# A change to a kernel

A Trainium2 kernel in Tile for eight cores. Each change is traced through the code before it is run; then its result is given, and at the end why.

## The inputs

From the reference program:

~~~python
D_MODEL = 1024
BATCH = 1
SEQ = 512
DEPTH = 2
CTX_LEN = 256
GRID_W = 64
N_EVEN = (DEPTH + 1) // 2
N_ODD = DEPTH // 2
EPS = 1e-6
RET_HEADS = 4
RET_HEAD_DIM = D_MODEL // 8
RET_W = RET_HEADS * RET_HEAD_DIM
RET_CHUNK = 128
ROPE_BASE = 10000.0
ROPE_PAIRS = (RET_HEAD_DIM // 8, 3 * RET_HEAD_DIM // 16, 3 * RET_HEAD_DIM // 16)
CONV_CH = D_MODEL // 2
CONV_K = 31
EVEN_IN = 4 * RET_W + 2 * CONV_CH
EVEN_MIX = RET_W + CONV_CH
POOL_CH = D_MODEL // 2
POOL_WINDOWS = (2, 4, 8, 16)
POOL_GROUPS = len(POOL_WINDOWS)
POOL_GC = POOL_CH // POOL_GROUPS
SG_CH = D_MODEL // 2
SG_GROUPS = 4
SG_GC = SG_CH // SG_GROUPS
SG_CHUNK = 128
ODD_IN = POOL_CH + 2 * SG_CH
ODD_MIX = POOL_CH + SG_CH
D_FF = ((8 * D_MODEL // 3 + 255) // 256) * 256
kernel_name = 'hybrid_retention_conformer_pool_gmlp_prefix_dit'
_first_inputs = setup_float32
_narrow_inputs = setup_float32
~~~

The reference program's inputs, by name, type and shape, before any split over the cores:

~~~text
x: bfloat16 [1, 512, 1024]
c: bfloat16 [1, 1024]
ctx: bfloat16 [1, 256, 1024]
c_ctx: bfloat16 [1024]
ada_w: bfloat16 [2, 1024, 6144]
ada_b: bfloat16 [2, 6144]
norm_w: bfloat16 [2, 2, 1024]
even_w_in: bfloat16 [1, 1024, 3072]
even_w_out: bfloat16 [1, 1024, 1024]
ret_decay_logit: bfloat16 [1, 2, 4]
conv_dw_w: bfloat16 [1, 31, 512]
conv_ln_w: bfloat16 [1, 512]
conv_ln_b: bfloat16 [1, 512]
odd_w_in: bfloat16 [1, 1024, 1536]
odd_w_out: bfloat16 [1, 1024, 1024]
pool_w: bfloat16 [1, 4, 128, 128]
pool_scale: bfloat16 [1, 512]
sg_ln_w: bfloat16 [1, 512]
sg_ln_b: bfloat16 [1, 512]
sg_w: bfloat16 [1, 4, 128, 128]
sg_b: bfloat16 [1, 4, 128]
ffn_w_gate: bfloat16 [2, 1024, 2816]
ffn_w_up: bfloat16 [2, 1024, 2816]
ffn_w_down: bfloat16 [2, 2816, 1024]
final_norm_w: bfloat16 [1024]
~~~

## The kernel

This version passes the check below. Parts that the changes do not touch are left out, as marked.

~~~python
import numpy as np
import ml_dtypes
import concourse.bass as bass
from concourse import mybir
BF = mybir.dt.bfloat16
F32 = mybir.dt.float32
AF = mybir.ActivationFunctionType
OP = mybir.AluOpType
G = [list(range(8))]
ALL = ("core_a", "core_b", "hbm")
EPS = 1e-6
POOL_WINDOWS = (2, 4, 8, 16)
def input_shard_spec():
    return {
        "ffn_w_gate": (None, None, ALL),
        "ffn_w_up": (None, None, ALL),
        "ffn_w_down": (None, ALL, None),
    }
def _rope_tables():
    l, lc = 512, 256
    pairs = (16, 24, 24)
    t = np.arange(l)
    xs = (np.full(l, float(lc)), (t // 64).astype(np.float64), (t % 64).astype(np.float64))
    cs = (np.arange(lc).astype(np.float64), np.zeros(lc), np.zeros(lc))
    def ang(ps):
        out = []
        for p, n in zip(ps, pairs):
            freq = 10000.0 ** (-np.arange(n) / n)
            out.append(p[:, None] * freq[None, :])
        return np.concatenate(out, axis=1)
# ... lines 31 to 35 left out
def _pool_tables():
    L = 512
    A = np.zeros((4, L, L))
# ... lines 39 to 48 left out
        g, sh = r // 2, r % 2
# ... lines 50 to 54 left out
def kernel(tc, ins, outs):
    nc = tc.nc
    V, A, GP, PE, SP = nc.vector, nc.scalar, nc.gpsimd, nc.tensor, nc.sync
# ... lines 58 to 72 left out
    ET = mybir.EngineType
# ... lines 74 to 79 left out
    ):
        cur = [P]
        def T(shape, dt, name):
            return cur[0].tile(shape, dt, name=name)
        def TP(shape, dt, name):
            return P.tile(shape, dt, name=name)
        pctr = [0]
        def PS(shape, dt=F32, b=None):
            if b is None:
                b = pctr[0] % 7
                pctr[0] += 1
            return PSP.tile(shape, dt, name="ps", tag=f"ps{b}")
        def bank(b=None):
            return PS([128, 512], b=b)
        def dep(i, on):
            tc.add_manual_dep(i.ins, on.ins.name, mybir.DependencyInfo(mybir.DependencyClass.Sync, mybir.DependencyReason.DATA), reason="dma order")
        bulk = []
        depth = [3]
        gate_on = [None]
        def bload(t, src):
            i = SP.dma_start(out=t, in_=src)
            if len(bulk) >= depth[0]:
                dep(i, bulk[-depth[0]])
            if gate_on[0] is not None:
                dep(i, gate_on[0])
                gate_on[0] = None
            bulk.append(i)
            return i
        def act(out, in_, func, **kw):
            return A.activation(out=out, in_=in_, func=func, **kw)
        def tt(out, a, b, op):
            return V.tensor_tensor(out=out, in0=a, in1=b, op=op)
        def ts(out, a, s1, op0, s2=None, op1=None):
            if op1 is None:
                return V.tensor_scalar(out=out, in0=a, scalar1=s1, scalar2=None, op0=op0)
            return V.tensor_scalar(out=out, in0=a, scalar1=s1, scalar2=s2, op0=op0, op1=op1)
        def stt(out, a, s1, b, op0, op1, **kw):
            return V.scalar_tensor_tensor(out=out, in0=a, scalar=s1, in1=b, op0=op0, op1=op1, **kw)
        LNEXP = "natural_log_exp_and_others"
# ... lines 119 to 128 left out
        ident = idp[:, 0, :]
# ... lines 130 to 140 left out
        ones = TP([128, 128], BF, "ones")
# ... lines 142 to 146 left out
        wbank = WPS.tile([128, 512], F32, name="wbank")
        def warm(n):
            for _ in range(n):
                PE.matmul(wbank[:], lhsT=ones[:], rhs=junk[:], start=True, stop=True)
        pid = nc.partition_id()
        hd = pid // 2
        sh = pid % 2
        ph = pid // 4
# ... lines 155 to 196 left out
        sgw = TP([128, 128], BF, "sgw")
        sgbr = TP([1, 128], BF, "sgbr")
        sglnb = TP([1, 128], BF, "sglnb")
        pown = TP([128, 2, 256], BF, "pown")
        phalo = TP([64, 256], BF, "phalo")
        plw = TP([128, 128], BF, "plw")
        def loads_tiny():
            SP.dma_start(out=sgbr[:], in_=ins["sg_b"][0][bass.ds(hd, 1), :])
            SP.dma_start(out=sglnb[:], in_=ins["sg_ln_b"][:, bass.ds(hd * 128, 128)])
            SP.dma_start(out=phalo[:], in_=halo_d[bass.ds(pid, 1)].rearrange("o p t -> (o p) t"))
            SP.dma_start(out=plw[:], in_=ins["pool_w"][0][bass.ds(hd, 1)].rearrange("o c d -> (o c) d"))
            bload(pown[:], own_d[bass.ds(pid, 1)].rearrange("o p b t -> (o p) b t"))
# ... lines 209 to 224 left out
        def loads_1b(a, b):
            for k in range(a, b, 2):
                bload(ada1[:, k:k + 2], adak[1][:, k:k + 2, bass.ds(pid * 768, 768)])
        def load_sgw():
            SP.dma_start(out=sgw[:], in_=ins["sg_w"][0][bass.ds(hd, 1)].rearrange("o q p -> (o q) p"))
        def load_ffn(i):
            wg_ = P.tile([128, 8, 352], BF, name=f"fwg{i}", tag="fwg")
            wu_ = P.tile([128, 8, 352], BF, name=f"fwu{i}", tag="fwu")
            wd_ = P.tile([128, 3, 1024], BF, name=f"fwd{i}", tag="fwd")
            for hf in range(2):
                for w_, nm in ((wg_, "ffn_w_gate"), (wu_, "ffn_w_up")):
                    bload(w_[:, 4 * hf:4 * hf + 4], ins[nm][i].rearrange("(k p) n -> p k n", p=128)[:, 4 * hf:4 * hf + 4])
            return wg_, wu_, wd_
        def load_down(i, wd_):
            bload(wd_[:, 0:2, :], ins["ffn_w_down"][i][0:256, :].rearrange("(k p) n -> p k n", p=128))
            bload(wd_[0:96, 2, :], ins["ffn_w_down"][i][256:352, :])
        def sigm(t, w):
            act(t, t, AF.Exp, scale=-1.0)
            act(t, t, AF.Ln, bias=w)
            act(t, t, AF.Exp, scale=-1.0)
# ... lines 245 to 249 left out
        V.tensor_copy(out=cs[:], in_=cps[:])
# ... lines 251 to 254 left out
        V.reciprocal(out=ce[:], in_=ce[:])
# ... lines 256 to 265 left out
        def sq_act(i):
            act(sqj[:], xt[:, i, :], AF.Square, accum_out=ssq[:, i:i + 1])
        def sq_dve(i):
            stt(sqv[:], xt[:, i, :], 1.0, xt[:, i, :], OP.mult, OP.mult, accum_out=ssq[:, i:i + 1])
        def rst_of(i):
            act(rst[:, i:i + 2], ssq[:, i:i + 2], AF.Ln, scale=1.0 / 1024, bias=epst[:])
            act(rst[:, i:i + 2], rst[:, i:i + 2], AF.Exp, scale=-0.5)
        def xnorm(i):
            ts(xn[:, i, :], xt[:, i, :], rst[:, i:i + 1], OP.mult)
# ... lines 275 to 284 left out
        V.tensor_copy(out=lgt[:], in_=lgb16[:])
# ... lines 286 to 298 left out
        V.tensor_copy(out=vA[:], in_=vAp[:])
# ... lines 300 to 309 left out
        ffn0 = load_ffn(0)
        with tc.collective(replica_groups=G, shared_outs=[modA[:]], sems=1) as cc:
            inc = cc.remote_dma_broadcast_einops(modA[:], modAs[:], remote_sem=cc.sems[0], repeat="R p j v -> S p R j v")
            cc.wait_inc(cc.sems[0], inc, acquire=[modA[:]])
        tpb = [PS([128, 2, 512], BF, b=3 + j) for j in range(4)]
        def xT(k, i):
            PE.transpose(tpb[k // 2][:, k % 2, 128 * i:128 * i + 128], xn[:, i, 128 * k:128 * k + 128], ident)
# ... lines 317 to 344 left out
        V.tensor_copy(out=cwT[:], in_=cwps[:])
# ... lines 346 to 359 left out
        def hqv(k):
            return hq[:, k, :, bass.ds(sh, 1), :].rearrange("p S o i -> p S (o i)")
        def v32(t):
            return t.rearrange("p (S i) -> p S i", i=32)
# ... lines 364 to 385 left out
        V.tensor_copy(out=U2[64:128, 14:526], in_=U2[0:64, 15:527])
# ... lines 387 to 408 left out
        def qtv(a):
            return ktv[:, a, :, bass.ds(sh, 1), :].rearrange("p S o i -> p S (o i)")
# ... lines 411 to 422 left out
        with tc.collective(replica_groups=G, shared_outs=[crecv[:]], sems=1) as cc:
            inc = cc.remote_dma_broadcast_einops(crecv[:], csend[:].rearrange("p (S t) -> p S t", t=32), remote_sem=cc.sems[0], rearrange="R p S t -> S p R t")
            cc.wait_inc(cc.sems[0], inc, acquire=[crecv[:]])
        for k in range(8):
            if k % 2 == 0:
# ... lines 428 to 430 left out
        def dview(j):
            src, s0 = (Ds, 384 - 128 * j) if j < 4 else (Dc, 128 - 128 * (j - 4))
            return src[:, s0:s0 + 512].rearrange("p (s u) -> p s u", u=64)[:, :, 0:32]
        vsb = T([128, 6, 128], BF, "vsb")
        ssb = T([128, 6, 256], BF, "ssb")
        def vmm(hf):
            vp_ = PS([128, 3, 128], b=5 if hf == 0 else 0)
            for i in range(3):
                for k in range(8):
                    c0 = (3 * hf + i) * 128
                    PE.matmul(vp_[:, i, :], lhsT=hT[:, k, c0:c0 + 128], rhs=wv[:, k, :], start=(k == 0), stop=(k == 7))
            return vp_
        def score(jj, b):
            sp_ = PS([128, 2, 256], b=b)
            for u in range(2):
                j = 2 * jj + u
                PE.matmul(sp_[:, u, :], lhsT=kro[:, 128 * j:128 * j + 128], rhs=qro[:], start=True, stop=True)
            return sp_
        def smul(jj, sp_):
            for u in range(2):
                j = 2 * jj + u
                tt(v32(ssb[:, j, :]), v32(sp_[:, u, :]), dview(j), OP.mult)
# ... lines 453 to 471 left out
        FB = [(0, 128), (128, 128), (256, 96)]
        def ffn_bias(l, wts, Bv):
            wg_, wu_, wd_ = wts
            bb = T([128, 8], BF, f"bb{l}")
            bs = TP([128, 6], F32, f"bs{l}")
            def prep():
                V.tensor_copy(out=bb[:], in_=Bv)
            def run():
                bps = PS([128, 6], b=2)
                for f, (f0, fn) in enumerate(FB):
                    for u, w in enumerate((wg_, wu_)):
                        for k in range(8):
                            PE.matmul(bps[0:fn, 2 * f + u:2 * f + u + 1], lhsT=w[:, k, f0:f0 + fn], rhs=bb[:, k:k + 1], start=(k == 0), stop=(k == 7))
                def fin():
                    V.tensor_copy(out=bs[:, 0:4], in_=bps[:, 0:4])
                    V.tensor_copy(out=bs[0:96, 4:6], in_=bps[0:96, 4:6])
                return fin
            return bs, prep, run
# ... lines 490 to 500 left out
        act(crs[:], cst2[:], AF.Ln, scale=1.0 / 512, bias=epst[:])
        act(crs[:], crs[:], AF.Exp, scale=-0.5)
        vBp = PS([128, 28], BF, b=5)
        PE.transpose(vBp[:], vecB[:], ident[0:28, 0:28])
        vB = TP([128, 28], F32, "vB")
        def mods_mm(name, w, nb, p_, ks, open_=False):
            for k in ks:
                for j in range(nb):
                    PE.matmul(p_[:, j:j + 1], lhsT=w[:, k, 128 * j:128 * j + 128], rhs=scT[:, k, 0:1], start=(k == 0 and j == 0), stop=(k == 7 and j == nb - 1), skip_group_check=True)
        def mods_add(name, p_, nb, vrow):
            s_ = T([128, nb], F32, name + "s")
            tt(s_[:], p_[:], vB[:, vrow:vrow + nb], OP.add)
            return s_
        def mods_ag(name, s_, nb):
            d_ = TP([128, 8, nb], F32, name)
            with tc.collective(replica_groups=G, shared_outs=[d_[:]], sems=1) as cc:
                inc = cc.remote_dma_broadcast_einops(d_[:], s_[:], remote_sem=cc.sems[0], repeat="R p j -> S p R j")
                cc.wait_inc(cc.sems[0], inc, acquire=[d_[:]])
            return d_[:].rearrange("p r j -> p (r j)")
        smul(2, s2_)
# ... lines 521 to 523 left out
        for j in range(6):
            PE.matmul(yps[:], lhsT=vsb[:, j, :], rhs=ssb[:, j, :], start=(j == 0), stop=(j == 5))
        V.tensor_copy(out=vB[:], in_=vBp[:])
        cpk = T([128, 4, 64], F32, "cpk")
        tt(gsl[:], gps, gz[:], OP.mult)
        for b in range(2):
            for sp in range(2):
                (V if b == 0 else GP).tensor_tensor(out=cpk[64 * b:64 * b + 64].rearrange("p c (t s) -> p c t s", s=2)[:, :, :, sp], in0=cce[64 * sp:64 * sp + 64].rearrange("p (c b) t -> p c b t", b=2)[:, :, b, :], in1=crs[64 * sp:64 * sp + 64].unsqueeze(1).to_broadcast([64, 4, 32]), op=OP.mult)
        sB = mods_add("modB", pB, 4, 2)
        mB = mods_ag("modB", sB, 4)
        csc = T([128, 4, 64], F32, "csc")
        csg = T([128, 4, 64], F32, "csg")
        ysq = T([128, 256], BF, "ysq")
        act(ysq[:], yps[:], AF.Square)
        for c in (2, 3):
            act(csc[:, c, :], cpk[:, c, :], AF.Identity, scale=vB[:, 12 + c:13 + c], bias=vB[:, 16 + c:17 + c])
        for c in (0, 1):
            ts(csc[:, c, :], cpk[:, c, :], vB[:, 12 + c:13 + c], OP.mult, vB[:, 16 + c:17 + c], OP.add)
        y2 = PS([128, 256], b=1)
        PE.matmul(y2[:], lhsT=ones[:], rhs=ysq[:], start=True, stop=True)
        yg = T([128, 256], F32, "yg")
        tt(yg[:], yps[:], gsl[:], OP.mult)
        ts(csg[:], csc[:], -40.0, OP.max)
        yr = T([128, 256], F32, "yr")
        act(yr[:], y2[:], AF.Ln, scale=1.0 / 128, bias=epst[:])
        act(csg[:], csg[:], AF.Exp, scale=-1.0)
        act(yr[:], yr[:], AF.Exp, scale=-0.5)
        rsend = T([128, 8, 32], BF, "rsend")
        ri = tt(rsend[:].rearrange("p S i -> p (S i)"), yg[:], yr[:], OP.mult)
        gate_on[0] = ri
        loads_1b(0, 6)
        def proj_first(w, rhs, ks, bks):
            ops_ = [PS([128, 4, 64], b=b) for b in bks]
            for n, k in enumerate(ks):
                for d in range(8):
                    PE.matmul(ops_[d // 4][:, d % 4, :], lhsT=w[:, k, 128 * d:128 * d + 128], rhs=rhs[:, k, :], start=(n == 0 and d % 4 == 0), stop=False, skip_group_check=True)
            return ops_
        mixT = T([128, 8, 64], BF, "mixT")
        rrecv = T([128, 8, 32], BF, "rrecv")
        with tc.collective(replica_groups=G, shared_outs=[rrecv[:]], sems=1) as cc:
            inc = cc.remote_dma_broadcast_einops(rrecv[:], rsend[:], remote_sem=cc.sems[0], rearrange="R p S t -> S p R t")
            cc.wait_inc(cc.sems[0], inc, acquire=[rrecv[:]])
        rrv = rrecv[:].rearrange("p (h s) i -> p h (s i)", s=2)
        act(csg[:], csg[:], AF.Ln, bias=onet[:])
        act(csg[:], csg[:], AF.Exp, scale=-1.0)
        tt(mixT[:, 4:8, :], csc[:], csg[:], OP.mult)
        xops = PS([128, 8, 64], BF, b=3)
        for k in range(8):
            PE.transpose(xops[:, k, :], xo[:, 128 * k:128 * k + 128], ident[0:64, 0:64])
        bs0, prep0, run0 = ffn_bias(0, ffn0, mB[:, 8:16])
        prep0()
        warm(2)
        x0 = TP([128, 8, 64], F32, "x0")
        act(x0[:], xops[:], AF.Copy)
        ops0 = proj_first(ewo, mixT, (4, 5, 6, 7), (0, 1))
        V.tensor_copy(out=mixT[:, 0:4, :], in_=rrv)
        def scale_vec(name, sc, nw):
            a = T([128, 8], F32, name)
            ts(a[:], sc, 1.0, OP.add)
            tt(a[:], a[:], nw, OP.mult)
            return a
        def bc(v, n, w=64):
            return v.unsqueeze(2).to_broadcast([128, n, w])
        def norm_begin(name, b):
            return PS([128, 65], b=b), P.tile([128, 8, 64], BF, name=name + "sq", tag="nsq")
        def norm_mm(st):
            for k in range(8):
                PE.matmul(st[0][:, 0:64], lhsT=ones[:], rhs=st[1][:, k, :], start=(k == 0), stop=(k == 7))
        def proj_second(name, ops_, w, rhs, ks, gate, xin, Av, b):
            x1 = TP([128, 8, 64], F32, name)
            xA = P.tile([128, 8, 64], BF, name=name + "A", tag="xA")
            st = norm_begin(name, b)
            for hh in range(2):
                for d in range(4 * hh, 4 * hh + 4):
                    for n, k in enumerate(ks):
                        PE.matmul(ops_[hh][:, d % 4, :], lhsT=w[:, k, 128 * d:128 * d + 128], rhs=rhs[:, k, :], start=False, stop=(n == 3 and d % 4 == 3), skip_group_check=True)
            for hh in range(2):
                a, b = 4 * hh, 4 * hh + 4
                for d in range(a, b):
                    stt(x1[:, d, :], ops_[hh][:, d % 4, :], gate[:, d:d + 1], xin[:, d, :], OP.mult, OP.add)
                tt(xA[:, a:b, :], x1[:, a:b, :], bc(Av[:, a:b], 4), OP.mult)
                act(st[1][:, a:b, :], x1[:, a:b, :], AF.Square)
            return x1, xA, st
        def ffn(l, hall, rall, bs, gate, wts, early, mid, inner, iouts):
            wg_, wu_, wd_ = wts
            rv = rall[:].rearrange("p r t -> p (r t)")
            if early is not None:
                early()
            warm(2)
            banks = [[bank(2 * f + u) for u in range(2)] for f in range(3)]
            for q in range(2):
                if q == 1 and mid is not None:
                    mid()
                for f, (f0, fn) in enumerate(FB):
                    for u, w in enumerate((wg_, wu_)):
                        for k in range(4 * q, 4 * q + 4):
                            PE.matmul(banks[f][u][0:fn, :], lhsT=w[:, k, f0:f0 + fn], rhs=hall[:, k].rearrange("p r t -> p (r t)"), start=(k == 0), stop=(k == 7))
            hid = cur[0].tile([128, 3, 512], BF, name=f"hid{l}", tag="hid")
            sl = cur[0].tile([128, 3, 512], BF, name=f"sl{l}", tag="sl")
            g1 = cur[0].tile([128, 3, 512], F32, name=f"g1{l}", tag="g1")
            u1 = cur[0].tile([128, 3, 512], F32, name=f"u1{l}", tag="u1")
            for f, (f0, fn) in enumerate(FB):
                tt(g1[0:fn, f, :], banks[f][0][0:fn, :], rv[0:fn], OP.mult)
                act(sl[0:fn, f, :], g1[0:fn, f, :], AF.Silu, bias=bs[0:fn, 2 * f:2 * f + 1])
                tt(u1[0:fn, f, :], banks[f][1][0:fn, :], rv[0:fn], OP.mult)
                stt(hid[0:fn, f, :], u1[0:fn, f, :], bs[0:fn, 2 * f + 1:2 * f + 2], sl[0:fn, f, :], OP.add, OP.mult)
            A.preload_act_table_set(LNEXP)
            rss = cur[0].tile([128, 8, 512], BF, name=f"rss{l}", tag="rss")
            PIECES = [(0, 2), (2, 4), (4, 6), (6, 7), (7, 8)]
            rsr = [cur[0].tile([128, 8, b - a, 64], BF, name=f"rsr{l}_{a}", tag=f"rsr{a}") for a, b in PIECES]
            dn = {}
            def d01(ds_):
                for d in ds_:
                    dn[d] = bank(d if d < 6 else d - 6)
                    for f in range(2):
                        PE.matmul(dn[d][:], lhsT=wd_[:, f, 128 * d:128 * d + 128], rhs=hid[:, f, :], start=(f == 0), stop=False)
            d01(range(0, 4))
            with tc.collective(replica_groups=G, shared_outs=[r[:] for r in rsr] + iouts, sems=11) as cc:
                for pc, (a, b) in enumerate(PIECES):
                    if pc > 1:
                        d01(range(a, b))
                    for d in range(a, b):
                        PE.matmul(dn[d][:], lhsT=wd_[0:96, 2, 128 * d:128 * d + 128], rhs=hid[0:96, 2, :], start=False, stop=True)
                    if b - a == 2:
                        act(rss[:, a, :], dn[a][:], AF.Copy, scale=gate[:, a:a + 1])
                        li = ts(rss[:, a + 1, :], dn[a + 1][:], gate[:, a + 1:a + 2], OP.mult)
                    elif a % 2 == 0:
                        act(rss[:, a, :], dn[a][:], AF.Copy, scale=gate[:, a:a + 1])
                    else:
                        li = ts(rss[:, a, :], dn[a][:], gate[:, a:a + 1], OP.mult)
                    inc = cc.remote_dma_broadcast_einops(rsr[pc][:], rss[:, a:b].rearrange("p d (S t) -> p d S t", t=64), remote_sem=cc.sems[pc], rearrange="R p d S t -> S p R d t")
                    cc.wait_inc(cc.sems[pc], inc, acquire=[rsr[pc][:]])
                inner(cc, PIECES, rsr, li)
        A01 = scale_vec("A01", mB[:, 16:24], vA[:, 8:16])
        x1, xA, st = proj_second("x1", ops0, ewo, mixT, (0, 1, 2, 3), mB[:, 0:8], x0, A01, 6)
        hall0 = TP([128, 8, 8, 64], BF, "hall")
        rall0 = TP([128, 8, 64], F32, "rall")
        rs0 = TP([128, 64], F32, "rs")
        def entry(xA, st, hall, rall, rs):
            warm(4)
            norm_mm(st)
            act(rs[:], st[0][:, 0:64], AF.Ln, scale=1.0 / 1024, bias=epst[:])
            ri_ = act(rs[:], rs[:], AF.Exp, scale=-0.5)
            A.preload_act_table_set("silu_and_others")
            with tc.collective(replica_groups=G, shared_outs=[hall[:], rall[:]], sems=3) as cc:
                for q in range(2):
                    inc = cc.remote_dma_broadcast_einops(hall[:, 4 * q:4 * q + 4], xA[:, 4 * q:4 * q + 4, :], remote_sem=cc.sems[q], repeat="R p k t -> S p k R t")
                    cc.wait_inc(cc.sems[q], inc, acquire=[hall[:, 4 * q:4 * q + 4]])
                inc = cc.remote_dma_broadcast_einops(rall[:], rs[:], remote_sem=cc.sems[2], repeat="R p t -> S p R t")
                cc.wait_inc(cc.sems[2], inc, acquire=[rall[:]])
            return ri_
        ri_ = entry(xA, st, hall0, rall0, rs0)
        fin0 = run0()
        pC = PS([128, 6], b=6)
        mods_mm("modC", ada1, 6, pC, range(0, 6), open_=True)
        fin0()
        epool.__exit__(None, None, None)
        lpool = tc.sbuf_pool(name="late", bufs=1, reuse_waits="tile")
        cur[0] = lpool.__enter__()
        owi = T([128, 8, 3, 128], BF, "owi")
        owo = T([128, 8, 1024], BF, "owo")
        owik = ins["odd_w_in"][0].rearrange("(k p) n -> p k n", p=128)
        owok = ins["odd_w_out"][0].rearrange("(k p) n -> p k n", p=128)
        def loads_2():
            for j, jj in enumerate((0, 2, 1)):
                bload(owi[:, :, j, :], owik[:, :, bass.ds(hd * 128 + 512 * jj, 128)])
        def loads_3():
            for k in (0, 2, 4, 6):
                bload(owo[:, k:k + 2, :], owok[:, k:k + 2, :])
        bbm = T([128, 8], BF, "bbm")
        bbw = T([128, 8, 128], BF, "bbw")
        A10 = T([128, 8], F32, "A10")
        A11 = T([128, 8], F32, "A11")
        x1A = T([128, 8, 64], F32, "x1A")
        mC = TP([128, 8, 6], F32, "modC")[:].rearrange("p r j -> p (r j)")
        wT = TP([128, 128], BF, "wT")
        mixs = TP([128, 2, 8, 64], BF, "mixs")
        GP.memset(mixs[:], 0.0)
        def mid0():
            mods_mm("modC", ada1, 6, pC, range(6, 8))
            sC = mods_add("modC", pC, 6, 6)
            mCt = mC.rearrange("p (r j) -> p r j", j=6)
            with tc.collective(replica_groups=G, shared_outs=[mCt], sems=1) as cc:
                inc = cc.remote_dma_broadcast_einops(mCt, sC[:], remote_sem=cc.sems[0], repeat="R p j -> S p R j")
                cc.wait_inc(cc.sems[0], inc, acquire=[mCt])
            GP.tensor_copy(out=bbm[:], in_=mC[:, 0:8])
            GP.tensor_copy(out=bbw[:], in_=mC[:, 0:8].unsqueeze(2).to_broadcast([128, 8, 128]))
            for a_, i_, v_ in ((A10, 8, 16), (A11, 32, 24)):
                GP.tensor_scalar(out=a_[:], in0=mC[:, i_:i_ + 8], scalar1=1.0, scalar2=None, op0=OP.add)
                GP.tensor_tensor(out=a_[:], in0=a_[:], in1=vA[:, v_:v_ + 8], op=OP.mult)
            GP.tensor_tensor(out=x1A[:], in0=x1[:], in1=bc(A10, 8), op=OP.mult)
        gate_on[0] = ri_
        depth[0] = 3
        loads_1b(6, 8)
        load_down(0, ffn0[2])
        load_sgw()
        loads_2()
        loads_tiny()
        loads_3()
        x2 = TP([128, 8, 64], F32, "x2")
        h1 = P.tile([128, 8, 64], BF, name="h1", tag="xA")
        nsq2 = T([128, 8, 2, 64], BF, "nsq2")
        rsx = T([128, 65], F32, "rsx")
        rsl = T([128, 65], F32, "rsl")
        rsall = T([128, 8, 65], F32, "rsall")
        bib = T([128, 257], F32, "bib")
        rws = T([1, 128], BF, "rws")
        tm = {}
        def inner0(cc, PCS, rsr, li):
            pre = PS([128, 512], b=6)
            for k in range(8):
                PE.matmul(pre[:, 0:256], lhsT=bbw[:, k, :], rhs=owi[:, k, 0:2, :], start=(k == 0), stop=(k == 7))
            for k in range(8):
                PE.matmul(pre[:, 256:257], lhsT=owi[:, k, 2, :], rhs=bbm[:, k:k + 1], start=(k == 0), stop=(k == 7))
            wtp = PS([128, 128], BF, b=2)
            PE.transpose(wtp[:], sgw[:], ident)
            act(bib[:], pre[:, 0:257], AF.Copy)
            act(wT[:], wtp[:], AF.Copy)
            st = PS([128, 65], b=6)
            sem = 5
            for pc, (a, b) in enumerate(PCS):
                sb_ = PS([128, b - a, 64], b=(3, 4, 5, 2, 3)[pc])
                for r in range(8):
                    PE.matmul(sb_[:], lhsT=ident, rhs=rsr[pc][:, r], start=(r == 0), stop=(r == 7))
                for d in range(a, b):
                    stt(h1[:, d, :], sb_[:, d - a, :], A10[:, d:d + 1], x1A[:, d, :], OP.mult, OP.add)
                inc = cc.remote_dma_broadcast_einops(hall0[:, a:b], h1[:, a:b, :], remote_sem=cc.sems[sem], repeat="R p k t -> S p k R t")
                cc.wait_inc(cc.sems[sem], inc, acquire=[hall0[:, a:b]])
                sem += 1
                tt(x2[:, a:b, :], sb_[:], x1[:, a:b, :], OP.add)
                act(nsq2[:, a:b], x2[:, a:b, :].unsqueeze(2).to_broadcast([128, b - a, 2, 64]), AF.Square)
            rwp = PS([1, 128], b=3)
            PE.matmul(rwp[:], lhsT=ones[:, 0:1], rhs=wT[:], start=True, stop=True)
            tm["t"] = PS([128, 256], b=0), PS([128, 256], b=1)
            tm["u"] = PS([128, 256], b=4)
            tm["h"] = PS([64, 128], b=5)
            tok = hall0[:].rearrange("p k r t -> p k (r t)")
            def inp(pc):
                a, b = PCS[pc]
                for k in range(a, b):
                    f, l_ = (k == 0), (k == 7)
                    for blk in range(2):
                        PE.matmul(tm["t"][blk][:], lhsT=tok[:, k, bass.ds(sh * 256 + 128 * blk, 128)], rhs=owi[:, k, 0:2, :], start=f, stop=l_)
                    PE.matmul(tm["u"][:], lhsT=owi[:, k, 2, :], rhs=tok[:, k, bass.ds(sh * 256, 256)], start=f, stop=l_)
                    PE.matmul(tm["h"][:], lhsT=tok[:, k, bass.ds(256 - sh * 64, 64)], rhs=owi[:, k, 0, :], start=f, stop=l_)
            inp(0)
            inp(1)
            nf = nsq2[:].rearrange("p k e t -> p k (e t)")
            for k in range(8):
                PE.matmul(st[:, 0:64], lhsT=ones[:], rhs=nf[:, k, 0:64], start=(k == 0), stop=(k == 7))
            for k in range(8):
                PE.matmul(st[:, 64:65], lhsT=nf[:, k, :], rhs=ones[:, 0:1], start=(k == 0), stop=(k == 7))
            act(rws[:], rwp[:], AF.Copy)
            act(rsl[:], st[:], AF.Ln, scale=1.0 / 1024, bias=epst[:])
            ri1 = act(rsx[:], rsl[:], AF.Exp, scale=-0.5)
            A.preload_act_table_set("gelu_and_others")
            inc = cc.remote_dma_broadcast_einops(rsall[:], rsx[:], remote_sem=cc.sems[sem], repeat="R p f -> S p R f")
            cc.wait_inc(cc.sems[sem], inc, acquire=[rsall[:]])
            for pc in (2, 3, 4):
                inp(pc)
            gate_on[0] = ri1
        ffn(0, hall0, rall0, bs0, mB[:, 24:32], ffn0, None, mid0, inner0, [hall0[:], rsall[:]])
        ffn1 = load_ffn(1)
        tps = PS([128, 128], b=2)
        PE.matmul(tps[:], lhsT=sglnb[:], rhs=rws[:], start=True, stop=False)
        PE.matmul(tps[:], lhsT=ones[0:1, :], rhs=sgbr[:], start=False, stop=True)
        rsT = T([128, 2], F32, "rsT")
        rsv = rsall[:, :, 64].rearrange("p (h b e) -> p h b e", b=2, e=2)
        for e in range(2):
            V.tensor_copy(out=rsT[64 * e:64 * e + 64, :], in_=rsv[64 * e:64 * e + 64, bass.ds(sh, 1), :, e].rearrange("p o b -> p (o b)"))
        rsh = T([64, 1], F32, "rsh")
        V.tensor_copy(out=rsh[:], in_=rsall[0:64, bass.ds(4 - sh, 1), 64])
        vt = T([128, 2, 128], F32, "vt")
        vg = T([128, 2, 128], BF, "vg")
        pcs = T([128, 2, 128], BF, "pcs")
        pch = T([64, 128], BF, "pch")
        for b in range(2):
            stt(vt[:, b, :], tm["t"][b][:, 128:256], rsT[:, b:b + 1], bib[:, 128:256], OP.mult, OP.add)
        act(vg[:], vt[:], AF.Gelu)
        for b in range(2):
            stt(pcs[:, b, :], tm["t"][b][:, 0:128], rsT[:, b:b + 1], bib[:, 0:128], OP.mult, OP.add)
        bst = T([128, 2, 6], F32, "bst")
        for b in range(2):
            V.bn_stats(out=bst[:, b, :], in_=vg[:, b, :])
        stt(pch[:], tm["h"][:], rsh[:], bib[0:64, 0:128], OP.mult, OP.add)
        us = T([128, 256], F32, "us")
        tt(us[:].rearrange("p (r t) -> p r t", t=64), tm["u"][:].rearrange("p (r t) -> p r t", t=64), rsall[:, bass.ds(sh * 4, 4), 0:64], OP.mult)
        uT = T([128, 2, 128], F32, "uT")
        act(uT[:].rearrange("p b t -> p (b t)"), us[:], AF.Gelu, bias=bib[:, 256:257])
        A.preload_act_table_set(LNEXP)
        uw = T([128, 2, 128], F32, "uw")
        utt = T([128, 2, 128], F32, "utt")
        vst = T([128, 8, 2, 6], F32, "vst")
        rmix = T([128, 2, 8, 64], BF, "rmix")
        mix1 = T([128, 8, 64], BF, "mix1")
        with tc.collective(replica_groups=G, shared_outs=[vst[:], rmix[:]], sems=3) as cc:
            inc = cc.remote_dma_broadcast_einops(vst[:], bst[:], remote_sem=cc.sems[0], repeat="R p b c -> S p R b c")
            cc.wait_inc(cc.sems[0], inc, acquire=[vst[:]])
            mp = PS([128, 256], b=3)
            PE.matmul(mp[:], lhsT=pcs[:, 0, :], rhs=pown[:, 0, :], start=True, stop=False)
            PE.matmul(mp[:], lhsT=pcs[:, 1, :], rhs=pown[:, 1, :], start=False, stop=False)
            PE.matmul(mp[:], lhsT=pch[:], rhs=phalo[:], start=False, stop=True)
            ms = T([128, 256], BF, "ms")
            act(ms[:], mp[:], AF.Copy)
            pp2 = PS([128, 256], b=5)
            PE.matmul(pp2[:], lhsT=plw[:], rhs=ms[:], start=True, stop=True)
            act(mixs[:, 0, bass.ds(sh * 4, 4), :], pp2[:].rearrange("p (r t) -> p r t", t=64), AF.Copy, scale=vB[:, 0:1])
            inc = cc.remote_dma_broadcast_einops(rmix[:, 0], mixs[:, 0], remote_sem=cc.sems[1], rearrange="R p S t -> S p R t")
            cc.wait_inc(cc.sems[1], inc, acquire=[rmix[:, 0]])
            tt(utt[:], uT[:], tps[:].unsqueeze(1).to_broadcast([128, 2, 128]), OP.mult)
            ts(uw[:], uT[:], vB[:, 1:2], OP.mult)
            bag = T([128, 2, 2], F32, "bag")
            vsv = vst[:].rearrange("p (g s) b c -> p s g b c", s=2)
            for b in range(2):
                V.bn_aggr(out=bag[:, b, :], in_=vsv[:, bass.ds(sh, 1), :, b, :].rearrange("p o g c -> p (o g) c"))
            vrs = T([128, 2], F32, "vrs")
            act(vrs[:], bag[:, :, 1], AF.Ln, bias=epst[:])
            act(vrs[:], vrs[:], AF.Exp, scale=-0.5)
            vc = T([128, 2, 128], BF, "vc")
            for b in range(2):
                ts(vc[:, b, :], vg[:, b, :], bag[:, b, 0:1], OP.subtract, vrs[:, b:b + 1], OP.mult)
            gp_ = PS([128, 2, 128], b=4)
            for b in range(2):
                PE.matmul(gp_[:, b, :], lhsT=vc[:, b, :], rhs=wT[:], start=True, stop=True)
            tt(uw[:], gp_[:], uw[:], OP.mult)
            tt(mixs[:, 1, bass.ds(sh * 4, 4), :], uw[:].rearrange("p b (e t) -> p (b e) t", t=64), utt[:].rearrange("p b (e t) -> p (b e) t", t=64), OP.add)
            inc = cc.remote_dma_broadcast_einops(rmix[:, 1], mixs[:, 1], remote_sem=cc.sems[2], rearrange="R p S t -> S p R t")
            cc.wait_inc(cc.sems[2], inc, acquire=[rmix[:, 1]])
        rmv = rmix[:].rearrange("p j (g s) t -> p j g s t", s=2)
        bs1, prep1, run1 = ffn_bias(1, ffn1, mC[:, 24:32])
        prep1()
        V.tensor_copy(out=mix1[:, 0:4, :], in_=rmv[:, 0, :, bass.ds(ph, 1), :].rearrange("p g o t -> p g (o t)"))
        fin1 = run1()
        ops1 = proj_first(owo, mix1, (0, 1, 2, 3), (0, 1))
        V.tensor_copy(out=mix1[:, 4:8, :], in_=rmv[:, 1, :, bass.ds(ph, 1), :].rearrange("p g o t -> p g (o t)"))
        fin1()
        x3, xA, st = proj_second("x3", ops1, owo, mix1, (4, 5, 6, 7), mC[:, 16:24], x2, A11, 6)
        fwv = T([128, 8], F32, "fwv")
        def early1():
            V.tensor_copy(out=fwv[:], in_=vB[:, 20:28])
        gate_on[0] = entry(xA, st, hall0, rall0, rs0)
        load_down(1, ffn1[2])
        x4 = T([128, 8, 64], F32, "x4")
        yw = T([128, 8, 64], BF, "yw")
        sq4 = T([128, 8, 64], BF, "sq4")
        ys = T([64, 2, 512], BF, "ys")
        yall = T([64, 2, 8, 512], BF, "yall")
        def inner1(cc, PCS, rsr, li):
            rst4 = PS([64, 1], b=6)
            ytp = [PS([64, 512], BF, b=b) for b in (4, 5)]
            def ysum(pc):
                a, b = PCS[pc]
                sb_ = PS([128, b - a, 64], b=(2, 3)[pc % 2])
                for r in range(8):
                    PE.matmul(sb_[:], lhsT=ident, rhs=rsr[pc][:, r], start=(r == 0), stop=(r == 7))
                tt(x4[:, a:b, :], sb_[:], x3[:, a:b, :], OP.add)
                act(sq4[:, a:b, :], x4[:, a:b, :], AF.Square)
                tt(yw[:, a:b, :], x4[:, a:b, :], bc(fwv[:, a:b], b - a), OP.mult)
            def ytr(pc):
                a, b = PCS[pc]
                for d in range(a, b):
                    PE.matmul(rst4[:], lhsT=sq4[:, d, :], rhs=ones[:, 0:1], start=(d == 0), stop=(d == 7))
                for d in range(a, b):
                    PE.transpose(ytp[d // 4][:, 128 * (d % 4):128 * (d % 4) + 128], yw[:, d, :], ident)
            ysum(0)
            ysum(1)
# ... lines 890 to 896 left out
            ytr(4)
            fr = T([64, 1], F32, "fr")
            act(fr[:], rst4[:], AF.Ln, scale=1.0 / 1024, bias=epst[0:64, :])
            act(fr[:], fr[:], AF.Exp, scale=-0.5)
            act(ys[:, 0, :], ytp[0][:], AF.Copy, scale=fr[:])
            ts(ys[:, 1, :], ytp[1][:], fr[:], OP.mult)
            for q in range(2):
                inc = cc.remote_dma_broadcast_einops(yall[:, q], ys[:, q, :], remote_sem=cc.sems[5 + q], repeat="R p f -> S p R f")
                cc.wait_inc(cc.sems[5 + q], inc, acquire=[yall[:, q]])
        ffn(1, hall0, rall0, bs1, mC[:, 40:48], ffn1, early1, None, inner1, [yall[:]])
        for q in range(2):
            SP.dma_start(out=out[0].rearrange("(r p) d -> p r d", p=64)[:, :, 512 * q:512 * q + 512], in_=yall[:, q])
        lpool.__exit__(None, None, None)
~~~

## The check

Each version is built for the chip and then run in the instruction-level simulator with its race detector on. The run must end, and the outputs must be finite and agree with the reference within bounds. A version can fail by a data race, a semaphore race, a deadlock, NaN or inf, wrong values, a read of memory that it has not written, or a refusal by the build. The simulator fills memory that was never written with NaN and refuses most reads of bytes that still belong to an earlier tile. Tile gives a tile its slot at its first write; tiles of one tag take their slots in the order in which the code first writes them, while other ready work may be reordered; a deadlock over slots is found when the kernel is built.

## Change 1, to the kernel above

~~~diff
--- before.py
+++ after.py
@@ -604,7 +604,7 @@
                 tt(xA[:, a:b, :], x1[:, a:b, :], bc(Av[:, a:b], 4), OP.mult)
                 act(st[1][:, a:b, :], x1[:, a:b, :], AF.Square)
             return x1, xA, st
-        def ffn(l, hall, rall, bs, gate, wts, early, mid, inner, iouts):
+        def ffn(l, hall, rall, bs, gate, wts, early, mid, inner, iouts, nsem):
             wg_, wu_, wd_ = wts
             rv = rall[:].rearrange("p r t -> p (r t)")
             if early is not None:
@@ -638,7 +638,7 @@
                     for f in range(2):
                         PE.matmul(dn[d][:], lhsT=wd_[:, f, 128 * d:128 * d + 128], rhs=hid[:, f, :], start=(f == 0), stop=False)
             d01(range(0, 4))
-            with tc.collective(replica_groups=G, shared_outs=[r[:] for r in rsr] + iouts, sems=11) as cc:
+            with tc.collective(replica_groups=G, shared_outs=[r[:] for r in rsr] + iouts, sems=5 + nsem) as cc:
                 for pc, (a, b) in enumerate(PIECES):
                     if pc > 1:
                         d01(range(a, b))
@@ -729,22 +729,35 @@
         bib = T([128, 257], F32, "bib")
         rws = T([1, 128], BF, "rws")
         tm = {}
+        uw = T([128, 2, 128], F32, "uw")
+        utt = T([128, 2, 128], F32, "utt")
+        vst = T([128, 8, 2, 6], F32, "vst")
+        rmix = T([128, 2, 8, 64], BF, "rmix")
+        mix1 = T([128, 8, 64], BF, "mix1")
+        rsT = T([128, 2], F32, "rsT")
+        rsh = T([64, 1], F32, "rsh")
+        vt = T([128, 2, 128], F32, "vt")
+        vg = T([128, 2, 128], BF, "vg")
+        pcs = T([128, 2, 128], BF, "pcs")
+        pch = T([64, 128], BF, "pch")
+        bst = T([128, 2, 6], F32, "bst")
+        us = T([128, 256], F32, "us")
+        uT = T([128, 2, 128], F32, "uT")
+        ms = T([128, 256], BF, "ms")
+        bag = T([128, 2, 2], F32, "bag")
+        vrs = T([128, 2], F32, "vrs")
+        vc = T([128, 2, 128], BF, "vc")
+        fout = {}
         def inner0(cc, PCS, rsr, li):
-            pre = PS([128, 512], b=6)
-            for k in range(8):
-                PE.matmul(pre[:, 0:256], lhsT=bbw[:, k, :], rhs=owi[:, k, 0:2, :], start=(k == 0), stop=(k == 7))
-            for k in range(8):
-                PE.matmul(pre[:, 256:257], lhsT=owi[:, k, 2, :], rhs=bbm[:, k:k + 1], start=(k == 0), stop=(k == 7))
-            wtp = PS([128, 128], BF, b=2)
-            PE.transpose(wtp[:], sgw[:], ident)
-            act(bib[:], pre[:, 0:257], AF.Copy)
-            act(wT[:], wtp[:], AF.Copy)
             st = PS([128, 65], b=6)
             sem = 5
+            wtp = PS([128, 128], BF, b=2)
             for pc, (a, b) in enumerate(PCS):
-                sb_ = PS([128, b - a, 64], b=(3, 4, 5, 2, 3)[pc])
+                sb_ = PS([128, b - a, 64], b=(3, 4, 5, 6, 3)[pc]) if pc != 3 else PS([128, b - a, 64], b=4)
                 for r in range(8):
                     PE.matmul(sb_[:], lhsT=ident, rhs=rsr[pc][:, r], start=(r == 0), stop=(r == 7))
+                if pc == 0:
+                    PE.transpose(wtp[:], sgw[:], ident)
                 for d in range(a, b):
                     stt(h1[:, d, :], sb_[:, d - a, :], A10[:, d:d + 1], x1A[:, d, :], OP.mult, OP.add)
                 inc = cc.remote_dma_broadcast_einops(hall0[:, a:b], h1[:, a:b, :], remote_sem=cc.sems[sem], repeat="R p k t -> S p k R t")
@@ -752,11 +765,17 @@
                 sem += 1
                 tt(x2[:, a:b, :], sb_[:], x1[:, a:b, :], OP.add)
                 act(nsq2[:, a:b], x2[:, a:b, :].unsqueeze(2).to_broadcast([128, b - a, 2, 64]), AF.Square)
-            rwp = PS([1, 128], b=3)
-            PE.matmul(rwp[:], lhsT=ones[:, 0:1], rhs=wT[:], start=True, stop=True)
+                if pc == 0:
+                    act(wT[:], wtp[:], AF.Copy)
+            pre = PS([128, 512], b=5)
+            for k in range(8):
+                PE.matmul(pre[:, 0:256], lhsT=bbw[:, k, :], rhs=owi[:, k, 0:2, :], start=(k == 0), stop=(k == 7))
+            for k in range(8):
+                PE.matmul(pre[:, 256:257], lhsT=owi[:, k, 2, :], rhs=bbm[:, k:k + 1], start=(k == 0), stop=(k == 7))
+            PE.matmul(pre[0:1, 384:512], lhsT=ones[:, 0:1], rhs=wT[:], start=True, stop=True)
             tm["t"] = PS([128, 256], b=0), PS([128, 256], b=1)
             tm["u"] = PS([128, 256], b=4)
-            tm["h"] = PS([64, 128], b=5)
+            tm["h"] = PS([64, 128], b=3)
             tok = hall0[:].rearrange("p k r t -> p k (r t)")
             def inp(pc):
                 a, b = PCS[pc]
@@ -766,103 +785,90 @@
                         PE.matmul(tm["t"][blk][:], lhsT=tok[:, k, bass.ds(sh * 256 + 128 * blk, 128)], rhs=owi[:, k, 0:2, :], start=f, stop=l_)
                     PE.matmul(tm["u"][:], lhsT=owi[:, k, 2, :], rhs=tok[:, k, bass.ds(sh * 256, 256)], start=f, stop=l_)
                     PE.matmul(tm["h"][:], lhsT=tok[:, k, bass.ds(256 - sh * 64, 64)], rhs=owi[:, k, 0, :], start=f, stop=l_)
-            inp(0)
-            inp(1)
             nf = nsq2[:].rearrange("p k e t -> p k (e t)")
             for k in range(8):
                 PE.matmul(st[:, 0:64], lhsT=ones[:], rhs=nf[:, k, 0:64], start=(k == 0), stop=(k == 7))
             for k in range(8):
                 PE.matmul(st[:, 64:65], lhsT=nf[:, k, :], rhs=ones[:, 0:1], start=(k == 0), stop=(k == 7))
-            act(rws[:], rwp[:], AF.Copy)
             act(rsl[:], st[:], AF.Ln, scale=1.0 / 1024, bias=epst[:])
-            ri1 = act(rsx[:], rsl[:], AF.Exp, scale=-0.5)
+            act(rsx[:], rsl[:], AF.Exp, scale=-0.5)
             A.preload_act_table_set("gelu_and_others")
+            act(bib[:], pre[:, 0:257], AF.Copy)
+            act(rws[:], pre[0:1, 384:512], AF.Copy)
             inc = cc.remote_dma_broadcast_einops(rsall[:], rsx[:], remote_sem=cc.sems[sem], repeat="R p f -> S p R f")
             cc.wait_inc(cc.sems[sem], inc, acquire=[rsall[:]])
-            for pc in (2, 3, 4):
+            sem += 1
+            for pc in range(5):
                 inp(pc)
-            gate_on[0] = ri1
-        ffn(0, hall0, rall0, bs0, mB[:, 24:32], ffn0, None, mid0, inner0, [hall0[:], rsall[:]])
-        ffn1 = load_ffn(1)
-        tps = PS([128, 128], b=2)
-        PE.matmul(tps[:], lhsT=sglnb[:], rhs=rws[:], start=True, stop=False)
-        PE.matmul(tps[:], lhsT=ones[0:1, :], rhs=sgbr[:], start=False, stop=True)
-        rsT = T([128, 2], F32, "rsT")
-        rsv = rsall[:, :, 64].rearrange("p (h b e) -> p h b e", b=2, e=2)
-        for e in range(2):
-            V.tensor_copy(out=rsT[64 * e:64 * e + 64, :], in_=rsv[64 * e:64 * e + 64, bass.ds(sh, 1), :, e].rearrange("p o b -> p (o b)"))
-        rsh = T([64, 1], F32, "rsh")
-        V.tensor_copy(out=rsh[:], in_=rsall[0:64, bass.ds(4 - sh, 1), 64])
-        vt = T([128, 2, 128], F32, "vt")
-        vg = T([128, 2, 128], BF, "vg")
-        pcs = T([128, 2, 128], BF, "pcs")
-        pch = T([64, 128], BF, "pch")
-        for b in range(2):
-            stt(vt[:, b, :], tm["t"][b][:, 128:256], rsT[:, b:b + 1], bib[:, 128:256], OP.mult, OP.add)
-        act(vg[:], vt[:], AF.Gelu)
-        for b in range(2):
-            stt(pcs[:, b, :], tm["t"][b][:, 0:128], rsT[:, b:b + 1], bib[:, 0:128], OP.mult, OP.add)
-        bst = T([128, 2, 6], F32, "bst")
-        for b in range(2):
-            V.bn_stats(out=bst[:, b, :], in_=vg[:, b, :])
-        stt(pch[:], tm["h"][:], rsh[:], bib[0:64, 0:128], OP.mult, OP.add)
-        us = T([128, 256], F32, "us")
-        tt(us[:].rearrange("p (r t) -> p r t", t=64), tm["u"][:].rearrange("p (r t) -> p r t", t=64), rsall[:, bass.ds(sh * 4, 4), 0:64], OP.mult)
-        uT = T([128, 2, 128], F32, "uT")
-        act(uT[:].rearrange("p b t -> p (b t)"), us[:], AF.Gelu, bias=bib[:, 256:257])
-        A.preload_act_table_set(LNEXP)
-        uw = T([128, 2, 128], F32, "uw")
-        utt = T([128, 2, 128], F32, "utt")
-        vst = T([128, 8, 2, 6], F32, "vst")
-        rmix = T([128, 2, 8, 64], BF, "rmix")
-        mix1 = T([128, 8, 64], BF, "mix1")
-        with tc.collective(replica_groups=G, shared_outs=[vst[:], rmix[:]], sems=3) as cc:
-            inc = cc.remote_dma_broadcast_einops(vst[:], bst[:], remote_sem=cc.sems[0], repeat="R p b c -> S p R b c")
-            cc.wait_inc(cc.sems[0], inc, acquire=[vst[:]])
-            mp = PS([128, 256], b=3)
+            tps = PS([128, 128], b=2)
+            PE.matmul(tps[:], lhsT=sglnb[:], rhs=rws[:], start=True, stop=False)
+            PE.matmul(tps[:], lhsT=ones[0:1, :], rhs=sgbr[:], start=False, stop=True)
+            rsv = rsall[:, :, 64].rearrange("p (h b e) -> p h b e", b=2, e=2)
+            for e in range(2):
+                V.tensor_copy(out=rsT[64 * e:64 * e + 64, :], in_=rsv[64 * e:64 * e + 64, bass.ds(sh, 1), :, e].rearrange("p o b -> p (o b)"))
+            for b in range(2):
+                stt(vt[:, b, :], tm["t"][b][:, 128:256], rsT[:, b:b + 1], bib[:, 128:256], OP.mult, OP.add)
+            act(vg[:], vt[:], AF.Gelu)
+            tt(us[:].rearrange("p (r t) -> p r t", t=64), tm["u"][:].rearrange("p (r t) -> p r t", t=64), rsall[:, bass.ds(sh * 4, 4), 0:64], OP.mult)
+            act(uT[:].rearrange("p b t -> p (b t)"), us[:], AF.Gelu, bias=bib[:, 256:257])
+            for b in range(2):
+                bi_ = V.bn_stats(out=bst[:, b, :], in_=vg[:, b, :])
+            inc = cc.remote_dma_broadcast_einops(vst[:], bst[:], remote_sem=cc.sems[sem], repeat="R p b c -> S p R b c")
+            cc.wait_inc(cc.sems[sem], inc, acquire=[vst[:]])
+            sem += 1
+            gate_on[0] = bi_
+            fout["f"] = load_ffn(1)
+            for b in range(2):
+                stt(pcs[:, b, :], tm["t"][b][:, 0:128], rsT[:, b:b + 1], bib[:, 0:128], OP.mult, OP.add)
+            V.tensor_copy(out=rsh[:], in_=rsall[0:64, bass.ds(4 - sh, 1), 64])
+            stt(pch[:], tm["h"][:], rsh[:], bib[0:64, 0:128], OP.mult, OP.add)
+            warm(3)
+            mp = PS([128, 256], b=5)
             PE.matmul(mp[:], lhsT=pcs[:, 0, :], rhs=pown[:, 0, :], start=True, stop=False)
             PE.matmul(mp[:], lhsT=pcs[:, 1, :], rhs=pown[:, 1, :], start=False, stop=False)
             PE.matmul(mp[:], lhsT=pch[:], rhs=phalo[:], start=False, stop=True)
-            ms = T([128, 256], BF, "ms")
             act(ms[:], mp[:], AF.Copy)
-            pp2 = PS([128, 256], b=5)
-            PE.matmul(pp2[:], lhsT=plw[:], rhs=ms[:], start=True, stop=True)
-            act(mixs[:, 0, bass.ds(sh * 4, 4), :], pp2[:].rearrange("p (r t) -> p r t", t=64), AF.Copy, scale=vB[:, 0:1])
-            inc = cc.remote_dma_broadcast_einops(rmix[:, 0], mixs[:, 0], remote_sem=cc.sems[1], rearrange="R p S t -> S p R t")
-            cc.wait_inc(cc.sems[1], inc, acquire=[rmix[:, 0]])
+            A.preload_act_table_set(LNEXP)
             tt(utt[:], uT[:], tps[:].unsqueeze(1).to_broadcast([128, 2, 128]), OP.mult)
             ts(uw[:], uT[:], vB[:, 1:2], OP.mult)
-            bag = T([128, 2, 2], F32, "bag")
+            pp2 = PS([128, 256], b=3)
+            PE.matmul(pp2[:], lhsT=plw[:], rhs=ms[:], start=True, stop=True)
+            ts(mixs[:, 0, bass.ds(sh * 4, 4), :], pp2[:].rearrange("p (r t) -> p r t", t=64), vB[:, 0:1], OP.mult)
+            inc = cc.remote_dma_broadcast_einops(rmix[:, 0], mixs[:, 0], remote_sem=cc.sems[sem], rearrange="R p S t -> S p R t")
+            cc.wait_inc(cc.sems[sem], inc, acquire=[rmix[:, 0]])
+            sem += 1
             vsv = vst[:].rearrange("p (g s) b c -> p s g b c", s=2)
             for b in range(2):
                 V.bn_aggr(out=bag[:, b, :], in_=vsv[:, bass.ds(sh, 1), :, b, :].rearrange("p o g c -> p (o g) c"))
-            vrs = T([128, 2], F32, "vrs")
             act(vrs[:], bag[:, :, 1], AF.Ln, bias=epst[:])
             act(vrs[:], vrs[:], AF.Exp, scale=-0.5)
-            vc = T([128, 2, 128], BF, "vc")
             for b in range(2):
                 ts(vc[:, b, :], vg[:, b, :], bag[:, b, 0:1], OP.subtract, vrs[:, b:b + 1], OP.mult)
+            warm(4)
             gp_ = PS([128, 2, 128], b=4)
             for b in range(2):
                 PE.matmul(gp_[:, b, :], lhsT=vc[:, b, :], rhs=wT[:], start=True, stop=True)
             tt(uw[:], gp_[:], uw[:], OP.mult)
             tt(mixs[:, 1, bass.ds(sh * 4, 4), :], uw[:].rearrange("p b (e t) -> p (b e) t", t=64), utt[:].rearrange("p b (e t) -> p (b e) t", t=64), OP.add)
-            inc = cc.remote_dma_broadcast_einops(rmix[:, 1], mixs[:, 1], remote_sem=cc.sems[2], rearrange="R p S t -> S p R t")
-            cc.wait_inc(cc.sems[2], inc, acquire=[rmix[:, 1]])
-        rmv = rmix[:].rearrange("p j (g s) t -> p j g s t", s=2)
+            inc = cc.remote_dma_broadcast_einops(rmix[:, 1], mixs[:, 1], remote_sem=cc.sems[sem], rearrange="R p S t -> S p R t")
+            cc.wait_inc(cc.sems[sem], inc, acquire=[rmix[:, 1]])
+            rmv = rmix[:].rearrange("p j (g s) t -> p j g s t", s=2)
+            V.tensor_copy(out=mix1[:, 0:4, :], in_=rmv[:, 0, :, bass.ds(ph, 1), :].rearrange("p g o t -> p g (o t)"))
+            warm(2)
+            fout["o"] = proj_first(owo, mix1, (0, 1, 2, 3), (0, 1))
+            V.tensor_copy(out=mix1[:, 4:8, :], in_=rmv[:, 1, :, bass.ds(ph, 1), :].rearrange("p g o t -> p g (o t)"))
+        ffn(0, hall0, rall0, bs0, mB[:, 24:32], ffn0, None, mid0, inner0, [hall0[:], rsall[:], vst[:], rmix[:]], 9)
+        ffn1 = fout["f"]
+        ops1 = fout["o"]
         bs1, prep1, run1 = ffn_bias(1, ffn1, mC[:, 24:32])
         prep1()
-        V.tensor_copy(out=mix1[:, 0:4, :], in_=rmv[:, 0, :, bass.ds(ph, 1), :].rearrange("p g o t -> p g (o t)"))
-        fin1 = run1()
-        ops1 = proj_first(owo, mix1, (0, 1, 2, 3), (0, 1))
-        V.tensor_copy(out=mix1[:, 4:8, :], in_=rmv[:, 1, :, bass.ds(ph, 1), :].rearrange("p g o t -> p g (o t)"))
-        fin1()
         x3, xA, st = proj_second("x3", ops1, owo, mix1, (4, 5, 6, 7), mC[:, 16:24], x2, A11, 6)
         fwv = T([128, 8], F32, "fwv")
         def early1():
             V.tensor_copy(out=fwv[:], in_=vB[:, 20:28])
         gate_on[0] = entry(xA, st, hall0, rall0, rs0)
         load_down(1, ffn1[2])
+        run1()()
         x4 = T([128, 8, 64], F32, "x4")
         yw = T([128, 8, 64], BF, "yw")
         sq4 = T([128, 8, 64], BF, "sq4")
@@ -903,7 +909,7 @@
             for q in range(2):
                 inc = cc.remote_dma_broadcast_einops(yall[:, q], ys[:, q, :], remote_sem=cc.sems[5 + q], repeat="R p f -> S p R f")
                 cc.wait_inc(cc.sems[5 + q], inc, acquire=[yall[:, q]])
-        ffn(1, hall0, rall0, bs1, mC[:, 40:48], ffn1, early1, None, inner1, [yall[:]])
+        ffn(1, hall0, rall0, bs1, mC[:, 40:48], ffn1, early1, None, inner1, [yall[:]], 2)
         for q in range(2):
             SP.dma_start(out=out[0].rearrange("(r p) d -> p r d", p=64)[:, :, 512 * q:512 * q + 512], in_=yall[:, q])
         lpool.__exit__(None, None, None)
~~~

### Trace

1. The diff, hunk by hunk.
 - `ffn` gains `nsem`.
 - The collective takes `sems=5 + nsem` instead of 11.
 - Eighteen `T(...)` declarations move above `inner0`, and `fout` is new.
 - In `inner0`, `pre` moves from bank 6 to bank 5 and from before the piece loop to after it. `rwp` becomes `pre[0:1, 384:512]`. The `sgw` transpose moves to piece 0. Piece 3's `sb_` moves from bank 2 to bank 4, and `tm["h"]` from bank 5 to bank 3.
 - The mixer of the odd layer, formerly in its own three-semaphore collective, moves into `inner0` along with `load_ffn(1)` and `proj_first`. `mp` goes to bank 5 and `pp2` to bank 3; the `pp2` evacuation moves to VectorE; `warm` calls are added.
 - `fin1` and `run1` become `run1()()` after `entry`.
 - The last `ffn` call passes 2.

2. Semaphores: do the indices fit, and is any used twice? The first `ffn` call passes 9, so 14 exist. Pieces 0 to 4 of the reduction use 0 to 4. In `inner0`, `sem = 5`; the pieces send on 5, 6, 7, 8, 9. `rsall` uses 10, then the new `sem += 1` gives 11 for `vst`, 12 for `rmix[:, 0]` and 13 for `rmix[:, 1]`. The last index is 13 of 14, each with one send and one `wait_inc`. In layer 1, `sems=7` and `inner1` uses `cc.sems[5 + q]`, that is 5 and 6. No wait can be met by another send's increment.

3. Destinations of remote writes: is every one declared? The call lists `[hall0[:], rsall[:], vst[:], rmix[:]]` beside the `rsr` tiles. The removed collective declared `vst` and `rmix`, so that entry handshake is replaced by the one of this collective. No core reads or writes `vst` or `rmix` before its `wait_inc`, so admitting peers earlier destroys nothing of theirs. Their bytes may lie over the early pool; that pool was exited before, and its readers stand earlier in the code than this collective.

4. PSUM bank 3, tag `ps3`: `dn[3]`, `sb_` of piece 0, `sb_` of piece 4, `tm["h"]`, `pp2`. `sb_` of piece 4 is last read by `tt(x2[...])`, which depends on nothing later. `tm["h"]` is last read by `stt(pch...)`; `pp2` needs `ms`, which needs `mp`, which needs `pch`. The chain points forward only.

5. Banks 4, 5, 6. The tuple names 6 for piece 3, the bank that `st` also takes; is it used? `if pc != 3 else PS([128, b - a, 64], b=4)` overrides it. Bank 4: `dn[4]`, piece 1, piece 3, `tm["u"]`, `gp_`. `tm["u"]` is read by the `us` multiply, which precedes `gp_`. Bank 5: `dn[5]`, piece 2, `pre`, `mp`. `pre` is read by the `bib` and `rws` copies on ScalarE, both needing only PE work already placed. Bank 6: `pC`, released by `mods_add` in `mid0`, then `st`.

6. Banks 0, 1, 2. `dn[6]` and `dn[7]` occupy 0 and 1, then `tm["t"]`, then the two `ops_` tiles of `proj_first`. `tm["t"]` is read by `vt` and by `pcs`; `pcs` feeds `mp`, `pp2`, `rmix[:, 0]` and so `mix1`, which `proj_first` reads. Bank 2: `dn[2]`, `wtp`, `tps`, then `bps` of `run1`, then `bank(2)` in `ffn(1)`. `tps` is read by `utt`. `bps` is emptied by the second call in `run1()()` before `ffn(1)` is reached. No slot cycle.

7. Is `pre` safe with three groups in one bank? The first group fills columns 0 to 255, the second column 256, the third partition 0 of columns 384 to 511. Each begins with `start=True`. The Trainium skill's page on PSUM states that this clears the written bits over the 2 KiB bank on the touched quadrants but not the data. The groups run one after another on TensorE, and none adds after a later start, so no partial sum is lost. The reads `pre[:, 0:257]` and `pre[0:1, 384:512]` touch only bytes that were written. Columns 257 to 383 are never read.

8. Does `wT` exist before its readers? At piece 0, `PE.transpose(wtp[:], sgw[:], ident)` follows the eight matmuls; `act(wT[:], wtp[:], AF.Copy)` follows at the end of that trip. The `pre` row sum and `gp_` come later. `sgw` is loaded by `load_sgw()` before `ffn(0)`. The output dtype BF of `wtp` is as before.

9. `proj_first` inside the collective leaves `ops1` open with `stop=False`; does anything start in banks 0 or 1 before `proj_second` closes them? After it come `prep1` (VectorE only) and `proj_second`, whose `norm_begin` uses bank 6. `run1` now stands after `proj_second` and on bank 2. `warm` writes only `wbank`. The accumulation survives.

10. `load_ffn(1)` moved into the collective: does it overwrite weights in use? Tags `fwg` and `fwu` hold layer 0's weights, whose readers are `run0` and the gate/up matmuls, all before the down projection that feeds `bi_`. The `fwd` tile is only named here; its first write is `load_down(1, ffn1[2])`, after the layer 0 down matmuls. The gate is `dep(i, bi_)`; `bi_` needs `vg`, hence `rsall` from peers, and none of those waits on a weight load of `load_ffn(1)`. Later loads wait on `bulk[-3]`, which are earlier loads. Even if remote sends shared the SP queue, the `vst` send stands before these loads and the later sends need nothing they provide in reverse. Whether the builder limits an ordinary load inside a collective, the Trainium skill does not say.

11. New operand: `ts(mixs[:, 0, ...], pp2..., vB[:, 0:1], OP.mult)`. VectorE reads one tensor from PSUM and a float32 per-partition scalar, and writes bf16 in SBUF; the PSUM page allows one PSUM tensor input. The shape is `[128, 4, 64]` on both sides. `mixs` was zeroed by `GP.memset` before. Slot 1 is written while slot 0 is being sent; the bytes are disjoint.

12. Moved reads. `bib` is written after the piece loop, before `vt`, `pcs`, `pch` and the `uT` bias. `rws` precedes `tps`. `rsT` and `rsh` read `rsall` after its acquire. `inp(0)` to `inp(4)` run after each piece's `wait_inc(..., acquire=[hall0[:, a:b]])`, with `start` at k = 0 and `stop` at k = 7; no other group starts in their four banks meanwhile. `bn_aggr` follows the `vst` acquire, and both `mix1` copies follow the `rmix` acquires.

13. Activation sets: after the `gelu_and_others` preload come Copy, Copy, Gelu, Gelu, Copy; after `LNEXP` come Ln and Exp. The Copy that fills `ms` is filler in every set. In `entry`, `silu_and_others` is loaded after Ln and Exp, and the moved `run1()()` uses only TensorE and VectorE.

14. `bs1`: `run1()()` writes `bs` before `ffn(1)` reads it as the Silu bias. `bb1` is written by `prep1()`, and `ffn1` now comes from `fout["f"]`, set when `ffn(0)` called `inner0`. `fout["o"]` is set likewise.

15. Space: the moved tiles keep shape, name and pool, since `cur[0]` is already the late pool. No tile is added, and `rwp` disappears from PSUM.

16. Weighing. Lines 890 to 896 of `inner1` are left out, but only its semaphore count changed, and its printed uses are 5 and 6. The riskiest new access is the early remote write into `vst` and `rmix`, closed by their entry in `iouts` and by the acquires. Next is `pre` sharing one bank among three groups, closed by their order on TensorE. The remaining doubt is a builder rule on loads or on 14 semaphores inside one collective. The forecast is a pass.

Verdict before the run: it passes the check (chance of passing: 79 in 100).

### Result

The version passed the check.

## Why change 1 passed

A near version read memory that it had not written, or went out of bounds:

~~~text
concourse.bass_interp.WorkerFailure: Worker process crashed during simulation: 2 (exit code 1), 3 (exit code 1), 4 (exit code 1), 5 (exit code 1), 6 (exit code 1)
Worker 2 raised RuntimeError: Attempt to read data for psum tensor ps_1101 (id: 53) accessed memory that's potentially conflicting with
- ps_1054 (line 91, id: 46)
(The other workers' errors are in this exception's `raised`, and on stderr.)
~~~

From that version to this one:

~~~diff
--- before.py
+++ after.py
@@ -757,5 +757,5 @@
                 for r in range(8):
                     PE.matmul(sb_[:], lhsT=ident, rhs=rsr[pc][:, r], start=(r == 0), stop=(r == 7))
-                if pc == 1:
+                if pc == 0:
                     PE.transpose(wtp[:], sgw[:], ident)
                 for d in range(a, b):
~~~

The riskiest place is `wtp`, a tile of tag `ps2` that is written and read under conditions inside the piece loop. `PE.transpose(wtp[:], sgw[:], ident)` stands under `if pc == 0:`, and `act(wT[:], wtp[:], AF.Copy)` stands under another `if pc == 0:` at the end of the same trip. The write is therefore traced before the read, and Tile orders ScalarE behind TensorE.

In the near version only the first condition differs, `pc == 1`. The copy of trip 0 is then traced before any write of `wtp`, so it has no transpose to wait for. The transpose of trip 1 comes after it and cannot supply that copy.

The message fits: a read of `ps_1101` touched bytes that may still belong to `ps_1054`. The message prints no Python names, but its ids fit `wtp` and `dn[2]`, the earlier holder of bank 2: counting the `PS` calls in code order, `dn[3]` to `dn[7]` and `st` stand between them, so `wtp` comes seven after `dn[2]`, as 53 does after 46.

The deciding rule is the checker's, given in its description and shown by the message: most reads of bytes that still belong to an earlier tile are refused, the near version's copy among them. Dependencies follow the order in which the code traces accesses.

After that copy, `wT` is ready for `pre[0:1, 384:512]` and `gp_`, both later in the code.

On a chip. No chip run of this version is shown, and a pass in the simulator leaves that open.

The trace in hindsight. The forecast was right. Step 8 decided it: it places the transpose after piece 0's eight matmuls and the copy "at the end of that trip". That is exactly the pairing the near version broke.

Recounted: 18 moved declarations, 14 semaphores with last index 13, and 7 in layer 1.

Step 16 ranked the `vst` and `rmix` writes as riskiest; the near version's fault lay in `wtp` instead.

The pass settles step 10's doubt about loads inside the collective, and step 16's about 14 semaphores, for this builder and simulator. Step 3's remark on the early pool's bytes was a guess, and step 16 left the unprinted part of `inner1` aside.

To carry over. When a tile's write and its read are moved into a loop under separate conditions, run the first trips by hand and check that the write is traced no later than the read, with both conditions naming the right trip.
